# A change to a kernel

A Trainium2 kernel in Tile. Each change is traced through the code before it is run; then its result is given, and at the end why.

## The inputs

From the reference program:

~~~python
D_MODEL = 1024
BATCH = 1
SEQ = 1024
DEPTH = 1
DEC_BATCH = 1
DEC_SEQ = 32
PAST_LEN = 128
CHUNK = 64
N_PAST_CHUNKS = 8
ATT_HEADS = 8
ATT_HEAD_DIM = 64
ATT_WIDTH = ATT_HEADS * ATT_HEAD_DIM
MAX_REL = 256
REL_SIZE = MAX_REL + CHUNK
M_HEADS = 4
M_HEAD_DIM = 128
M_WIDTH = M_HEADS * M_HEAD_DIM
CONV_W = 4
D_FF = -(-8 * D_MODEL // (3 * 256)) * 256
IN_WIDTH = 3 * ATT_WIDTH + 4 * M_WIDTH + 2 * M_HEADS + 2 * D_MODEL
EPS = 1e-6
NEG = -1e30
kernel_name = 'hybrid_stream_bandattn_mlstm_step'
_drawn_inputs = setup_inputs
def setup_inputs(seed: int = 0) -> dict:
    key = jax.random.key(seed)
    ks = jax.random.split(key, 32)
    f32 = jnp.float32
    D = D_MODEL
    def nrm(k, shape, scale):
        return jax.random.normal(k, shape, f32) * scale
    pc = min(N_PAST_CHUNKS * CHUNK, PAST_LEN)
    b_if = jnp.concatenate([
        nrm(ks[14], (DEPTH, M_HEADS), 0.1),
        jnp.linspace(3.0, 6.0, M_HEADS, dtype=f32)[None, :] + nrm(ks[15], (DEPTH, M_HEADS), 0.1),
    ], axis=-1)
    return {
        'x_prompt': nrm(ks[0], (BATCH, SEQ, D), 1.0),
        'x_sample': nrm(ks[1], (DEC_BATCH, DEC_SEQ, D), 1.0),
        'cache_k': nrm(ks[2], (DEPTH, DEC_BATCH, pc, ATT_HEADS, ATT_HEAD_DIM), 1.0),
        'cache_v': nrm(ks[3], (DEPTH, DEC_BATCH, pc, ATT_HEADS, ATT_HEAD_DIM), 1.0),
        'state_conv': nrm(ks[4], (DEPTH, DEC_BATCH, CONV_W - 1, 2 * M_WIDTH), 1.0),
        'state_C': nrm(ks[5], (DEPTH, DEC_BATCH, M_HEADS, M_HEAD_DIM, M_HEAD_DIM), 1.0),
        'state_n': nrm(ks[6], (DEPTH, DEC_BATCH, M_HEADS, M_HEAD_DIM), 1.0),
        'state_m': nrm(ks[7], (DEPTH, DEC_BATCH, M_HEADS), 1.0),
        'c_prompt': nrm(ks[8], (BATCH, D), 1.0),
        'c_sample': nrm(ks[9], (DEC_BATCH, D), 1.0),
        'w_ada': nrm(ks[10], (DEPTH, D, 6 * D), 0.5 * D ** -0.5),
        'b_ada': nrm(ks[11], (DEPTH, 6 * D), 0.02),
        'g_mix': 1.0 + nrm(ks[12], (DEPTH, D), 0.02),
        'w_in': nrm(ks[13], (DEPTH, D, IN_WIDTH), D ** -0.5),
        'b_if': b_if,
        'conv_w': nrm(ks[16], (DEPTH, CONV_W, 2 * M_WIDTH), CONV_W ** -0.5),
        'conv_b': nrm(ks[17], (DEPTH, 2 * M_WIDTH), 0.02),
        'rel_bias': nrm(ks[18], (DEPTH, ATT_HEADS, REL_SIZE), 0.5),
        'mh_gain': 1.0 + nrm(ks[19], (DEPTH, M_WIDTH), 0.02),
        'w_br_att': nrm(ks[20], (DEPTH, ATT_WIDTH, D), ATT_WIDTH ** -0.5),
        'w_br_mlstm': nrm(ks[21], (DEPTH, M_WIDTH, D), M_WIDTH ** -0.5),
        'w_out': nrm(ks[22], (DEPTH, D, D), D ** -0.5),
        'g_ffn': 1.0 + nrm(ks[23], (DEPTH, D), 0.02),
        'w_gate_up': nrm(ks[24], (DEPTH, D, 2 * D_FF), D ** -0.5),
        'w_down': nrm(ks[25], (DEPTH, D_FF, D), D_FF ** -0.5),
        'g_final': 1.0 + nrm(ks[26], (D,), 0.02),
    }
def setup_inputs(seed=0):
    import zlib
    import numpy as np
    out = dict(_drawn_inputs(seed))
    spreads = {}
    factors = {'cache_k': 3.1, 'rel_bias': 4.908, 'mh_gain': 28.668, 'g_ffn': 8.0, 'g_final': 7.47}
    for name, (base, spread) in spreads.items():
        noise = np.random.default_rng([zlib.crc32(name.encode()), seed]).standard_normal(out[name].shape)
        drawn = base * np.exp(spread * noise) if base else spread * noise
        out[name] = jnp.asarray(drawn.astype(out[name].dtype))
    for name, factor in factors.items():
        out[name] = (out[name] * factor).astype(out[name].dtype)
    return out
~~~

## The kernel

This version passes the check below. Parts that the changes do not touch are left out, as marked.

~~~python
from contextlib import ExitStack
import concourse.bass as bass
import concourse.tile as tile
from concourse import mybir
from concourse.masks import make_identity
from concourse._compat import with_exitstack
F32 = mybir.dt.float32
F32R = mybir.dt.float32r
BF16 = mybir.dt.bfloat16
AF = mybir.ActivationFunctionType
ALU = mybir.AluOpType
ENG = mybir.EngineType
PSUM = bass.MemoryType.PSUM
DRAM = bass.MemoryType.DRAM
P = 128
D = 1024
S = 1024
TS = 32
T = S + TS
NT = 352
TILES = [(0, NT), (NT, 2 * NT), (2 * NT, 3 * NT)]
KD = D // P
H = 8
DH = 64
MH = 4
DFF = 2816
NF = DFF // P
EPS = 1e-6
BIG = 1e30
WIN = 640
FLEN = 767
NB = 9
NC = NB * MH
QA, KA, VA, QM, KM, VM, OM, GT, GA, GM = 0, 512, 1024, 1536, 2048, 2560, 3072, 3584, 3592, 4616
R_ADA, R_GMIX, R_GFFN, R_GAIN, R_CW, R_CB, R_C = 0, 48, 56, 64, 68, 100, 108
PASSES = ((0, 0), (1, 0), (0, 1))
def col_segments(lo, hi):
    out = []
    if lo < S:
        out.append((0, lo, min(hi, S)))
    if hi > S:
        out.append((1, max(lo, S), hi))
    return out
class Weights:
    def __init__(self):
        self.blocks = []
        self.loaded = self.split_n = self.done = 0
    def add(self, block):
        self.blocks.append(block)
    def advance(self):
        blocks = self.blocks
        n = len(blocks)
        while self.done < n and blocks[self.done][2] == 0:
            self.done += 1
        while True:
            if self.split_n < min(n, self.done + 2) and self.split_n < self.loaded:
                x = blocks[self.split_n]
                x[3] = x[1](x[3])
                self.split_n += 1
            elif self.loaded < min(n, self.split_n + 3):
                x = blocks[self.loaded]
                x[3] = x[0]()
                self.loaded += 1
            else:
                return
    def use(self, w):
        self.advance()
        assert any(w is x for x in self.blocks[self.done:self.split_n])
        return w[3]
    def used(self, w):
        w[2] -= 1
class Side:
    def __init__(self):
        self.jobs = []
        self.later = []
    def start(self, gen, steps, ticks, delay=0):
        job = [gen, steps / ticks, -delay * steps / ticks]
        self.jobs.append(job)
        return job
    def step(self, job):
        try:
            next(job[0])
            return True
        except StopIteration:
            self.jobs.remove(job)
            return False
    def tick(self):
        for job in list(self.jobs):
            job[2] += job[1]
            while job[2] >= 1.0 and job in self.jobs:
                job[2] -= 1.0
                self.step(job)
    def drain(self, job):
        while job in self.jobs:
            self.step(job)
    def flush(self):
        todo, self.later = self.later, []
        for fn in todo:
            fn()
@with_exitstack
def hybrid_stream_step(
# ... lines 102 to 104 left out
    c_prompt, c_sample, w_ada, b_ada, g_mix, w_in, b_if, conv_w, conv_b, rel_row,
    mh_gain, w_br_att, w_br_mlstm, w_out, g_ffn, w_gate_up, w_down, g_final,
    y_prompt, y_sample, new_k_p, new_v_p, new_conv_p, new_C_p, new_n_p, new_m_p,
    new_k_s, new_v_s, new_conv_s, new_C_s, new_n_s, new_m_s,
    dbg=None,
):
    nc = tc.nc
    dbg = dbg or {}
    pe, act, dve, pool, sp = nc.tensor, nc.scalar, nc.vector, nc.gpsimd, nc.sync
    xp, xs_in = x_prompt[0], x_sample[0]
    w_in, w_ada, w_out, w_down = w_in[0], w_ada[0], w_out[0], w_down[0]
    w_bra, w_brm, w_gu = w_br_att[0], w_br_mlstm[0], w_gate_up[0]
    cp = ctx.enter_context(tc.tile_pool(name="const", bufs=1))
    slots = ctx.enter_context(tc.tile_pool(name="slots", bufs=16))
    wraw = ctx.enter_context(tc.tile_pool(name="wraw", bufs=3))
    wsp = ctx.enter_context(tc.tile_pool(name="wsp", bufs=2))
    tmp = ctx.enter_context(tc.tile_pool(name="tmp", bufs=4))
    dr = ctx.enter_context(tc.tile_pool(name="scratch", bufs=1, space=DRAM))
    mm = ctx.enter_context(tc.tile_pool(name="mm", bufs=3, space=PSUM))
    ps = ctx.enter_context(tc.tile_pool(name="ps", bufs=1, space=PSUM))
# ... lines 125 to 127 left out
    def nm(s):
        uid[0] += 1
        return f"{s}_{uid[0]}"
    def slot(shape, dt=F32):
        return slots.tile(shape, dt, tag="s", name=nm("s"))
    def tmpt(shape=(P, T), dt=F32):
        return tmp.tile(list(shape), dt, tag="t", name=nm("t"))
    def mmt():
        return mm.tile([P, 512], F32, tag="mm", name=nm("mm"))
    def ps_s():
        return ps.tile([P, 1024], F32, tag="S", name=nm("psS"))
    def ps_t():
        return ps.tile([P, 1024], F32, tag="PT", name=nm("psT"))
    def ps_v():
        return ps.tile([P, 512], F32, tag="pv", name=nm("psV"))
    def f(ap):
        return ap.bitcast(F32)
    side = Side()
    W = Weights()
    ident = cp.tile([P, P], F32, name="ident")
    make_identity(nc, ident)
    ones = cp.tile([P, 2], F32, name="ones")
    pool.memset(ones, 1.0)
    mhalf = cp.tile([P, 16], F32, name="mhalf")
    pool.memset(mhalf, -0.5)
    prow = tmpt((P, P))
    sp.dma_start(prow[R_C:R_C + 8], c_prompt.rearrange("o (r c) -> (o r) c", c=P))
    sp.dma_start(prow[R_C + 8:R_C + 16], c_sample.rearrange("o (r c) -> (o r) c", c=P))
    xtok = []
    for i in range(KD):
        if i % 2 == 0:
            xt = slot([P, 2, D])
            xtok += [xt[:, 0], xt[:, 1]]
        sp.dma_start(xtok[i], xp[i * P:(i + 1) * P])
    xsm = slot([TS, D])
    sp.dma_start(xsm, xs_in)
    sp.dma_start(prow[R_ADA:R_ADA + 48], b_ada.rearrange("o (r c) -> (o r) c", c=P))
# ... lines 165 to 169 left out
    NR = R_C + 16
    cols = cp.tile([P, NR], F32, name="cols")
    csil = cp.tile([P, 2, KD], F32, name="csil")
    def param_cols():
        pt = ps_v()
        pe.transpose(pt[:, :NR], prow[:NR], ident[:NR, :NR])
        dve.tensor_copy(cols, pt[:, :NR])
        act.activation(csil, cols[:, R_C:R_C + 16].rearrange("p (c k) -> p c k", c=2), AF.Silu)
    def bc2(ap):
        return ap.unsqueeze(1).to_broadcast([P, 2, KD])
    def bcast_cols(dst, col, widths, base):
        at, i = base, 0
        while i < len(widths):
            pt = mmt()
            o, start = 0, at
            while i < len(widths) and o + widths[i] <= 512:
                n = widths[i]
                pe.matmul(pt[:, o:o + n], col[:n, i:i + 1].to_broadcast([n, P]), ident[:n, :n],
                          start=True, stop=True)
                o += n
                i += 1
            act.activation(dst[:, start:start + o], pt[:, :o], AF.Copy)
            at += o
    ssq = cp.tile([P, NB], F32, name="ssq")
    pool.memset(ssq, 1.0)
    rstd = cp.tile([P, NB], F32, name="rstd")
    xres = dr.tile([KD, P, T], F32, name="xres")
    xTs, xns = [], []
    for j in range(KD):
        if j % 2 == 0:
            xT2 = slot([P, 2, T])
        xTs.append(xT2[:, j % 2])
    was = []
    for k in range(KD - 1):
        wa = slot([P, 2048])
        sp.dma_start(wa, w_ada[k * P:(k + 1) * P, 0:2048])
        was.append(wa)
    def square_sum(i):
        n = P if i < 8 else TS
        src = xtok[i] if i < 8 else xsm
        junk = tmpt((P, D), BF16)
        dve.tensor_tensor_reduce(junk[:n], src, src, 1.0, 0.0, ALU.mult, ALU.add, ssq[:n, i:i + 1])
    def x_transposes(g, j):
        pt = mmt()
        for i in range(4):
            pe.transpose(pt[:, i * P:(i + 1) * P], xtok[g * 4 + i][:, j * P:(j + 1) * P], ident)
        act.activation(xTs[j][:, g * 512:(g + 1) * 512], pt, AF.Copy)
    for g in range(2):
        for i in range(4):
# ... lines 219 to 222 left out
    for j0 in range(0, KD, 4):
        pt = mmt()
        for j in range(j0, j0 + 4):
            pe.transpose(pt[:, (j - j0) * TS:(j - j0 + 1) * TS], xsm[:, j * P:(j + 1) * P], ident[:TS, :TS])
        for j in range(j0, j0 + 4):
            act.activation(xTs[j][:, S:T], pt[:, (j - j0) * TS:(j - j0 + 1) * TS], AF.Copy)
    wa = slot([P, 2048])
    sp.dma_start(wa, w_ada[(KD - 1) * P:, 0:2048])
    was.append(wa)
    param_cols()
    pool.tensor_scalar(ssq, ssq, 1.0 / D, EPS, op0=ALU.mult, op1=ALU.add)
    pool.tensor_tensor(rstd, ssq, mhalf[:, :NB], op=ALU.pow)
    RB = tmpt()
    def normalised(j):
        if j % 2 == 0:
            xn2 = slot([P, 2, T])
            xns.extend([xn2[:, 0], xn2[:, 1]])
        dve.tensor_tensor(xns[j], xTs[j], RB, op=ALU.mult)
# ... lines 241 to 249 left out
    sh1 = cp.tile([P, 2, KD], F32, name="sh1")
    s1 = cp.tile([P, 2, KD], F32, name="s1")
    def first_mod():
        arow = slot([2, 2048])
        act.activation(arow[:, :1024], psA[0][:2], AF.Copy)
        dve.tensor_copy(arow[:, 1024:], psA[1][:2])
        pt = ps_v()
        for b in range(16):
            pe.transpose(pt[:, 2 * b:2 * b + 2], arow[:, b * P:(b + 1) * P], ident[:2, :2])
        p3 = pt[:, :32].rearrange("p (b c) -> p c b", c=2)
        dve.tensor_tensor(sh1, p3[:, :, 0:8], bc2(cols[:, R_ADA:R_ADA + 8]), op=ALU.add)
        dve.tensor_tensor(s1, p3[:, :, 8:16], bc2(cols[:, R_ADA + 8:R_ADA + 16]), op=ALU.add)
        dve.tensor_scalar(s1, s1, 1.0, None, op0=ALU.add)
        dve.tensor_tensor(s1, s1, bc2(cols[:, R_GMIX:R_GMIX + 8]), op=ALU.mult)
    hs = []
    def first_h(j):
        h = slot([P, 2, T], F32R)
        hp = tmpt()
        for c, a, b in col_segments(0, T):
            act.activation(h[:, 0, a:b], xns[j][:, a:b], AF.Identity, bias=sh1[:, c, j:j + 1],
                           scale=s1[:, c, j:j + 1])
            pool.tensor_scalar(hp[:, a:b], xns[j][:, a:b], s1[:, c, j:j + 1], sh1[:, c, j:j + 1],
                               op0=ALU.mult, op1=ALU.add)
        dve.tensor_tensor(h[:, 1], hp, f(h[:, 0]), op=ALU.subtract)
        hs.append(h)
    def weight(parts, nk, uses=3, cuts=1):
        def load():
            raw = wraw.tile([P, KD, P], F32, tag="wraw", name=nm("wraw"))
            k = 0
            for src in parts:
                n = src.shape[0] // P
                sp.dma_start(raw[:, k:k + n], src.rearrange("(k p) c -> p k c", p=P))
                k += n
            return raw
        def split(raw):
            wt = wsp.tile([P, 2, KD, P], F32R, tag="wsp", name=nm("wsp"))
            for c in range(cuts):
                ks = slice(c * nk // cuts, (c + 1) * nk // cuts)
                act.activation(wt[:, 0, ks], raw[:, ks], AF.Copy)
                eng = pool if cuts > 1 else dve
                eng.tensor_tensor(wt[:, 1, ks], raw[:, ks], f(wt[:, 0, ks]), op=ALU.subtract)
            return wt
        return [load, split, uses, None]
    def unit(w, w0, xt, lo, hi, last=True):
        wt = W.use(w)
        pt = mmt()
        n = len(xt)
        for k in range(n):
            for q, (a, b) in enumerate(PASSES):
                pe.matmul(pt[:, :hi - lo], wt[:, a, w0 + k], xt[k][:, b, lo:hi],
                          start=(k == 0 and q == 0), stop=(k == n - 1 and q == 2))
            if k == n // 2:
                side.flush()
            if k % 2 == 1:
                side.tick()
        if last:
            W.used(w)
        return pt[:, :hi - lo]
    def first_units(w):
        wt = W.use(w)
        pts = [mmt() for _ in TILES]
        for k in range(KD):
            first_h(k)
            for pt, (lo, hi) in zip(pts, TILES):
                for q, (a, b) in enumerate(PASSES):
                    pe.matmul(pt[:, :hi - lo], wt[:, a, k], hs[k][:, b, lo:hi],
                              start=(k == 0 and q == 0), stop=(k == KD - 1 and q == 2))
        for _ in TILES:
            W.used(w)
        return [pt[:, :hi - lo] for pt, (lo, hi) in zip(pts, TILES)]
    def split_to(dst, src, lo, hi):
        act.activation(dst[:, 0, lo:hi], src, AF.Copy)
        dve.tensor_tensor(dst[:, 1, lo:hi], src, f(dst[:, 0, lo:hi]), op=ALU.subtract)
    gp_cm = tc.tile_pool(name="gates", bufs=1)
    gp = gp_cm.__enter__()
    att_cm = tc.tile_pool(name="att", bufs=2)
    ap_ = att_cm.__enter__()
    ya_d = dr.tile([4, P, T], F32, name="ya_d")
    rb_d = dr.tile([H, P, FLEN], F32, name="rb_d")
    g_d = dr.tile([16, P, T], F32, name="g_d")
    m_d = dr.tile([NC, P], F32, name="m_d")
    def w_cols(c0):
        return weight([w_in[:, c0:c0 + P]], KD)
    plan = []
    att_q, att_k, att_v, vst_t, kf_t, vf_t = {}, {}, {}, {}, {}, {}
    def k_block(hp):
        w = w_cols(KA + hp * P)
        def run():
            kt = att_k[hp] = slot([P, 2, T], F32R)
            kf = ap_.tile([P, T - 512], F32, tag="kf", name=nm("kf"), bufs=1)
            first = first_units(w) if hp == 0 else None
            for t, (lo, hi) in enumerate(TILES):
                pt = first[t] if hp == 0 else unit(w, 0, hs, lo, hi)
                split_to(kt, pt, lo, hi)
                a = max(lo, 512)
                if a < hi:
                    act.activation(kf[:, a - 512:hi - 512], pt[:, a - lo:], AF.Copy)
            W.advance()
            side.later.append(lambda: k_tail(hp, kf))
        run.w = w
        return run
    def k_tail(hp, kf):
        pt = mmt()
        for i in range(4):
            pe.transpose(pt[:, i * P:(i + 1) * P], kf[:, i * P:(i + 1) * P], ident)
        put_tokens(pt, new_k_p, hp)
        pt = mmt()
        pe.transpose(pt[:TS, :P], kf[:, 512:], ident)
        stg = ap_.tile([P, 4, P], F32, tag="stg", name=nm("stg"), bufs=2)
        dve.tensor_copy(stg[:TS, 0], pt[:TS, :P])
        sp.dma_start(new_k_s[0, 0].rearrange("t h d -> t (h d)")[:, hp * P:(hp + 1) * P], stg[:TS, 0])
    def put_tokens(pt, out, hp):
        stg = ap_.tile([P, 4, P], F32, tag="stg", name=nm("stg"), bufs=2)
        act.activation(stg, pt.rearrange("p (i c) -> p i c", i=4), AF.Copy)
        sp.dma_start(out[0, 0].rearrange("(i p) h d -> p i (h d)", p=P)[:, :, hp * P:(hp + 1) * P], stg)
    def v_block(hp):
        w = w_cols(VA + hp * P)
        def run():
            vf = tmpt()
            for lo, hi in TILES:
                pt = unit(w, 0, hs, lo, hi)
                act.activation(vf[:, lo:hi], pt, AF.Copy)
            W.advance()
            side.later.append(lambda: v_tail(hp, vf))
        run.w = w
        return run
    def v_tail(hp, vf):
        vt = att_v[hp] = slot([P, 2, KD, P], F32R)
        vst = vst_t[hp] = ap_.tile([TS, 2, P], F32R, tag="vst", name=nm("vst"))
        for g in range(2):
# ... lines 380 to 387 left out
        pt = mmt()
        pe.transpose(pt[:TS, :P], vf[:, S:T], ident)
        stg = ap_.tile([P, 4, P], F32, tag="stg", name=nm("stg"), bufs=2)
        dve.tensor_copy(stg[:TS, 0], pt[:TS, :P])
        sp.dma_start(new_v_s[0, 0].rearrange("t h d -> t (h d)")[:, hp * P:(hp + 1) * P], stg[:TS, 0])
        dve.tensor_copy(vst[:, 0], stg[:TS, 0])
        dve.tensor_tensor(vst[:, 1], stg[:TS, 0], f(vst[:, 0]), op=ALU.subtract)
    def q_block(hp):
        w = w_cols(QA + hp * P)
        def run():
            qt = att_q[hp] = slot([P, 2, T], F32R)
            if hp == 0:
                ckv = cache_loads()
            for lo, hi in TILES:
                pt = unit(w, 0, hs, lo, hi)
                act.activation(qt[:, 0, lo:hi], pt, AF.Copy, scale=DH ** -0.5)
                dve.scalar_tensor_tensor(qt[:, 1, lo:hi], pt, DH ** -0.5, f(qt[:, 0, lo:hi]),
                                         op0=ALU.mult, op1=ALU.subtract)
            if hp == 0:
                side.later.append(lambda: cache_kv(ckv))
        run.w = w
        return run
    def gate_block(g, j):
        w = w_cols((GA, GM)[g] + j * P)
        def run():
            raw = tmpt()
            for lo, hi in TILES:
                pt = unit(w, 0, hs, lo, hi)
                act.activation(raw[:, lo:hi], pt, AF.Copy)
            sp.dma_start(g_d[2 * j + g], raw)
        run.w = w
        return run
    ckv_t = []
    def cache_loads():
        ckv = tmpt((P, 2, 512))
        sp.dma_start(ckv[:, 0], cache_k[0, 0].rearrange("t h d -> t (h d)"))
        sp.dma_start(ckv[:, 1], cache_v[0, 0].rearrange("t h d -> t (h d)"))
        sp.dma_start(rb_d, bass.AP(rel_row.tensor, rel_row.offset, [[FLEN, H], [0, P], [1, FLEN]]))
        return ckv
    def cache_kv(ckv):
        t = slot([P, 2, 2, 512], F32R)
        cv, ck = t[:, 0], t[:, 1].rearrange("p s (g t) -> p s g t", g=4)
        pt = mmt()
        for g in range(4):
            pe.transpose(pt[:, g * P:(g + 1) * P], ckv[:, 0, g * P:(g + 1) * P], ident)
        pt4 = pt.rearrange("p (g t) -> p g t", g=4)
        act.activation(ck[:, 0], pt4, AF.Copy)
        dve.tensor_tensor(ck[:, 1], pt4, f(ck[:, 0]), op=ALU.subtract)
        dve.tensor_copy(cv[:, 0], ckv[:, 1])
        dve.tensor_tensor(cv[:, 1], ckv[:, 1], f(cv[:, 0]), op=ALU.subtract)
        ckv_t.extend([ck, cv])
    def rel_bias_tile(h):
        bt = ap_.tile([P, WIN], F32, tag="bias", name=nm("bias"))
        base = rb_d[h]
        sp.dma_start(bt, bass.AP(base.tensor, base.offset + 127, [[FLEN - 1, P], [1, WIN]]))
        pool.memset(bt[0:64, 576:640], -BIG)
        pool.memset(bt[64:128, 0:64], -BIG)
        return bt
    def attention(hp):
# ... lines 447 to 451 left out
        def scores(it):
# ... lines 453 to 458 left out
            st = ap_.tile([P, WIN], F32, tag="st", name=nm("st"), bufs=3)
            mx = ap_.tile([P, 4], F32, tag="mx", name=nm("mx"), bufs=4)
# ... lines 461 to 485 left out
        def normalise(st, mx, n, w):
            dve.reciprocal(mx[:n, 3:4], mx[:n, 2:3])
            pool.tensor_scalar(st[:n, :w], st[:n, :w], mx[:n, 3:4], 1.0, op0=ALU.mult, op1=ALU.mult)
        def transposed(st, n, w):
            pT = ps_t()
            pv = ap_.tile([P, 2, WIN], F32R, tag="pT", name=nm("pT"))
# ... lines 492 to 501 left out
            return pT, pv, cuts
        def low_part(pT, pv, cuts):
            for m, a, b in cuts:
                dve.tensor_tensor(pv[:m, 1, a:b], pT[:m, a:b], f(pv[:m, 0, a:b]), op=ALU.subtract)
# ... lines 506 to 548 left out
    ATT_STEPS = 21
    GT9 = gp.tile([P, NB, 8], F32, name="gates9")
    bif = gp.tile([P, 8], F32, name="bif")
    scol = gp.tile([P, 24], F32, name="scol")
    vms = gp.tile([TS, 2, 2, P + 1], F32, name="vms")
    gw = gp.tile([P, 6, NC], F32, name="gw")
    gt = gp.tile([NC, 7, P], F32, name="gt")
    mrow = gp.tile([1, 4, NC], F32, name="mrow")
    mcol = gp.tile([NC, 2], F32, name="mcol")
    wc = gp.tile([P, 4, NC], F32, name="wc")
    ncv = gp.tile([P, 6, KD], F32, name="ncv")
    tri = gp.tile([P, P], F32, name="tri")
    maskbig = gp.tile([P, P], F32, name="maskbig")
# ... lines 562 to 575 left out
        pt = mmt()
# ... lines 577 to 579 left out
    def vm_block(pr):
        wd = 256 + (8 if pr == 0 else 0)
        def load():
            raw = slot([P, KD, 264])
            sp.dma_start(raw[:, :, :256],
                         w_in[:, VM + pr * 256:VM + (pr + 1) * 256].rearrange("(k p) c -> p k c", p=P))
            if pr == 0:
                sp.dma_start(raw[:, :, 256:264], w_in[:, GT:GT + 8].rearrange("(k p) c -> p k c", p=P))
            return raw
        def split(raw):
            wh, wl = slot([P, KD, 264], F32R), slot([P, KD, 264], F32R)
            act.activation(wh[:, :, :wd], raw[:, :, :wd], AF.Copy)
            dve.tensor_tensor(wl[:, :, :wd], raw[:, :, :wd], f(wh[:, :, :wd]), op=ALU.subtract)
            return wh, wl
# ... lines 594 to 620 left out
    def gcol(i):
        return gw[:, i].rearrange("p (b h) -> p b h", b=NB)
# ... lines 623 to 649 left out
        pt = mmt()
# ... lines 651 to 658 left out
        pt = mmt()
# ... lines 660 to 667 left out
        pt = mmt()
# ... lines 669 to 688 left out
        pt = mmt()
# ... lines 690 to 695 left out
        act.activation(WI, M, AF.Exp, bias=mcol[:, 0:1], scale=-1.0)
# ... lines 697 to 701 left out
        act.activation(WS, cT, AF.Exp, bias=mcol[:, 1:2])
# ... lines 703 to 705 left out
        pt = mmt()
# ... lines 707 to 731 left out
        cuts = ((dst[:, 0:S], 0, S), (dst[:, S:T], S + 3, TS))
# ... lines 733 to 747 left out
    def mlstm(pr):
        mp = mp_t[0]
        h0 = 2 * pr
        for job in conv_jobs + gate_jobs:
            side.drain(job)
        C = mp.tile([P, 2, P + 1], F32, tag="C", name=nm("C"), bufs=3)
# ... lines 754 to 757 left out
        def state_out(C, oc, on):
            for hh in range(2):
                sp.dma_start(oc[0, 0, h0 + hh], C[:, hh, :P])
                sp.dma_start(on[0, 0, h0 + hh:h0 + hh + 1].rearrange("o d -> d o"), C[:, hh, P:P + 1])
        def first(i):
            n = P if i < 8 else TS
            t0 = i * P
            mb = mp.tile([P, 2, P], F32, tag="mb", name=nm("mb"), bufs=3)
# ... lines 766 to 773 left out
            Wt = mp.tile([P, 2, P], F32, tag="W", name=nm("W"), bufs=3)
# ... lines 775 to 779 left out
            kw = mp.tile([P, 2, P], F32, tag="kw", name=nm("kw"))
# ... lines 781 to 785 left out
        def weigh(pa, Wt, n):
            sv = pa[:n, :256].rearrange("p (h t) -> p h t", h=2)[:, :, :n]
            dve.scalar_tensor_tensor(Wt[:n, :, :n], sv, P ** -0.5, Wt[:n, :, :n], op0=ALU.mult, op1=ALU.mult)
        def second(i, Wt, kw, n, t0):
            if i == 8:
                state_out(st["C"], new_C_p, new_n_p)
                C = st["C"] = mp.tile([P, 2, P + 1], F32, tag="C", name=nm("C"), bufs=3)
# ... lines 793 to 795 left out
            C = st["C"]
# ... lines 797 to 806 left out
            num = mp.tile([P, 2, P + 1], F32, tag="num", name=nm("num"), bufs=4)
# ... lines 808 to 811 left out
            Cn = mp.tile([P, 2, P + 1], F32, tag="C", name=nm("C"), bufs=3)
# ... lines 813 to 818 left out
            dn = mp.tile([P, 4, 2], F32, tag="dn", name=nm("dn"), bufs=3)
# ... lines 820 to 823 left out
            sq = mp.tile([P, P], F32, tag="sq", name=nm("sq"))
# ... lines 825 to 830 left out
        def scaled(num, dn, n):
            for hh in range(2):
                dve.tensor_scalar(num[:n, hh, :P], num[:n, hh, :P], dn[:n, 1, hh:hh + 1], dn[:n, 3, hh:hh + 1],
                                  op0=ALU.mult, op1=ALU.mult)
        def third(num, n, t0):
            pt = ps_v()
            for hh in range(2):
                pe.transpose(pt[:, hh * P:hh * P + n], num[:n, hh, :P], ident[:n, :n])
            for hh in range(2):
                act.activation(hT[:, hh, t0:t0 + n], pt[:, hh * P:hh * P + n], AF.Copy,
                               scale=cols[:, R_GAIN + h0 + hh:R_GAIN + h0 + hh + 1])
        a, b, c = {}, {}, {}
        for i in range(NB + 3):
# ... lines 844 to 854 left out
            if 0 <= i - 1 < NB:
                _, Wt, kw, n, t0 = a.pop(i - 1)
                b[i - 1] = second(i - 1, Wt, kw, n, t0) + (n, t0)
            yield
        state_out(st["C"], new_C_s, new_n_s)
    ML_STEPS = 2 * (NB + 3)
    amod2 = cp.tile([P, 4, 2, KD], F32, name="amod2")
    gt1, sh2, s2, gt2 = (amod2[:, i] for i in range(4))
    def ada_rest():
        for ch in range(8):
            ac = tmpt((P, 2, 512))
            for k in range(KD):
                wa = gp.tile([P, 512], F32, tag="wa", name=nm("wa"), bufs=2)
                sp.dma_start(wa, w_ada[k * P:(k + 1) * P, 2 * D + ch * 512:2 * D + (ch + 1) * 512])
                for c in range(2):
                    if k == 0:
                        dve.tensor_scalar(ac[:, c], wa, csil[:, c, 0:1], None, op0=ALU.mult)
                    else:
                        dve.scalar_tensor_tensor(ac[:, c], wa, csil[:, c, k:k + 1], ac[:, c],
                                                 op0=ALU.mult, op1=ALU.add)
                    yield
            pt = mmt()
            for c in range(2):
                for j in range(4):
                    o = c * 4 + j
                    pe.matmul(pt[:, o:o + 1], ac[:, c, j * P:(j + 1) * P], ones[:, 0:1], start=True, stop=True)
            r0 = R_ADA + 2 * KD + ch * 4
            dve.tensor_tensor(amod2[:, ch // 2, :, (ch % 2) * 4:(ch % 2 + 1) * 4],
                              pt[:, :8].rearrange("p (c k) -> p c k", c=2),
                              cols[:, r0:r0 + 4].unsqueeze(1).to_broadcast([P, 2, 4]), op=ALU.add)
            yield
        dve.tensor_scalar(s2, s2, 1.0, None, op0=ALU.add)
        dve.tensor_tensor(s2, s2, bc2(cols[:, R_GFFN:R_GFFN + KD]), op=ALU.mult)
    ADA_STEPS = 136
    om = [None, None]
    ym, ya = [], []
    def om_block(b):
        w = w_cols(OM + b * P)
        def run():
            if b % 2 == 0:
                om[b // 2] = slot([P, 2, T])
            for lo, hi in TILES:
                pt = unit(w, 0, hs, lo, hi)
                act.activation(om[b // 2][:, b % 2, lo:hi], pt, AF.Copy)
        run.w = w
        return run
    def branch_operands():
        for b in range(4):
            o = om[b // 2][:, b % 2]
            act.activation(o, o, AF.Sigmoid)
            dve.tensor_tensor(o, o, hm_n[b // 2][:, b % 2], op=ALU.mult)
            y = slot([P, 2, T], F32R)
            yield
            split_to(y, o, 0, T)
            ym.append(y)
            yield
        if "ym" in dbg:
            for h in range(MH):
                sp.dma_start(dbg["ym"][h], om[h // 2][:, h % 2])
        for b in range(4):
            raw = tmpt()
            sp.dma_start(raw, ya_d[b])
            y = slot([P, 2, T], F32R)
            split_to(y, raw, 0, T)
            ya.append(y)
            yield
    BR_STEPS = 12
    def chain(*gens):
        for g in gens:
            yield from g
    def b_qkv(hp):
        return [k_block(hp), v_block(hp), q_block(hp)]
    gates = [(g, j) for j in range(KD) for g in range(2)]
    def b_gates(a, b):
        return [gate_block(g, j) for g, j in gates[a:b]]
    def mix(a, b):
        out = []
        for i, x in enumerate(a):
            out.append(x)
            out += b[i * len(b) // len(a):(i + 1) * len(b) // len(a)]
        return out
    def open_mls():
        att_cm.__exit__(None, None, None)
        mls_cm = tc.tile_pool(name="mls", bufs=2)
        mp_t.append(mls_cm.__enter__())
        mp_t.append(mls_cm)
    def conv_rows():
        yield
        pt = mmt()
        pe.transpose(pt[:48, :P], ncv, ident)
        ncr = tmpt((48, P))
        dve.tensor_copy(ncr, pt[:48, :P])
        sp.dma_start(new_conv_p[0, 0].rearrange("j (r c) -> (j r) c", c=P), ncr[0:24])
        sp.dma_start(new_conv_s[0, 0].rearrange("j (r c) -> (j r) c", c=P), ncr[24:48])
    nothing = lambda: None
    segs = [
        (nothing, b_qkv(0), None, 0),
        (nothing, mix(b_qkv(1), b_gates(0, 2)), lambda: attention(0), ATT_STEPS),
        (nothing, mix(b_qkv(2), b_gates(2, 4)), lambda: attention(1), ATT_STEPS),
# ... lines 954 to 956 left out
        (open_mls, [vm_block(1), conv_block(2), conv_block(6), conv_block(3), conv_block(7)],
         lambda: mlstm(0), ML_STEPS),
        (nothing, [om_block(b) for b in range(4)] + b_gates(6, 16),
         lambda: chain(mlstm(1), conv_rows(), branch_operands()), ML_STEPS + BR_STEPS + 3),
    ]
    for _, blocks, _, _ in segs:
        for run in blocks:
            W.add(run.w)
    w_merge = [weight([w_bra[:, j * P:(j + 1) * P], w_brm[:, j * P:(j + 1) * P]], KD) for j in range(KD)]
    parts = [TILES[:2], TILES[2:]]
    w_o = [[weight([w_out[:, j * P:(j + 1) * P]], KD, len(p), 3 - len(p)) for j in range(KD)] for p in parts]
    groups = [range(0, 6), range(6, 12), range(12, 17), range(17, 22)]
    w_f, w_d = {}, {}
    for gi, grp in enumerate(groups):
        for fb in grp:
            w_f[fb] = (weight([w_gu[:, fb * P:(fb + 1) * P]], KD),
                       weight([w_gu[:, DFF + fb * P:DFF + (fb + 1) * P]], KD))
        for pi, p in enumerate(parts if gi == len(groups) - 1 else [TILES]):
            for j in range(KD):
                w_d[gi, pi, j] = weight([w_down[grp[0] * P:(grp[-1] + 1) * P, j * P:(j + 1) * P]], len(grp), len(p))
    for w in w_merge + w_o[0] + w_o[1]:
        W.add(w)
    for gi, grp in enumerate(groups):
        for fb in grp:
            W.add(w_f[fb][0])
            W.add(w_f[fb][1])
        for pi in range(2 if gi == len(groups) - 1 else 1):
            for j in range(KD):
                W.add(w_d[gi, pi, j])
    W.advance()
    first_mod()
    for j in range(KD):
        sp.dma_start(xres[j], xTs[j])
    for i, (before, blocks, gen, steps) in enumerate(segs):
        before()
        job = None
        if i == 1:
            ada = side.start(ada_rest(), ADA_STEPS, 400)
        if gen is not None:
            ticks = sum(4 * run.w[2] for run in blocks)
            delay = 13 if i >= 5 else 0
            job = side.start(gen(), steps, ticks - delay - 4, delay)
        for run in blocks:
            run()
        if job:
            side.drain(job)
    side.drain(ada)
    side.flush()
    mp_t[1].__exit__(None, None, None)
    gp_cm.__exit__(None, None, None)
    x2p = ctx.enter_context(tc.tile_pool(name="x2p", bufs=1))
    x2 = [x2p.tile([P, T], F32, name=f"x2_{j}") for j in range(KD)]
    merged = []
    for j in range(KD):
        ga, gm = tmpt(), tmpt()
        sp.dma_start(ga, g_d[2 * j])
        sp.dma_start(gm, g_d[2 * j + 1])
        sp.dma_start(x2[j], xres[j])
        mg = slot([P, 2, T], F32R)
        for lo, hi in TILES:
            act.activation(gm[:, lo:hi], gm[:, lo:hi], AF.Sigmoid)
            act.activation(ga[:, lo:hi], ga[:, lo:hi], AF.Sigmoid)
            pm = unit(w_merge[j], 4, ym, lo, hi, False)
            dve.tensor_tensor(gm[:, lo:hi], pm, gm[:, lo:hi], op=ALU.mult)
            pa = unit(w_merge[j], 0, ya, lo, hi)
            dve.tensor_tensor(ga[:, lo:hi], pa, ga[:, lo:hi], op=ALU.mult)
            dve.tensor_tensor(ga[:, lo:hi], ga[:, lo:hi], gm[:, lo:hi], op=ALU.add)
            split_to(mg, ga[:, lo:hi], lo, hi)
        merged.append(mg)
    ss, rb2 = tmpt(), tmpt()
    h2 = []
    def modulate(j, lo, hi):
        hp = x2p.tile([P, NT], F32, tag="sl", name=nm("hp"), bufs=4)
        for c, a, b in col_segments(lo, hi):
            hv = hp[:, a - lo:b - lo]
            dve.scalar_tensor_tensor(hv, x2[j][:, a:b], s2[:, c, j:j + 1], rb2[:, a:b], op0=ALU.mult, op1=ALU.mult)
            act.activation(h2[j][:, 0, a:b], hv, AF.Identity, bias=sh2[:, c, j:j + 1])
            dve.scalar_tensor_tensor(h2[j][:, 1, a:b], hv, sh2[:, c, j:j + 1], f(h2[j][:, 0, a:b]),
                                     op0=ALU.add, op1=ALU.subtract)
    def second_norm(tiles):
        a0, a1 = tiles[0][0], tiles[-1][1]
        subs = [(a, min(a + P, a1)) for a in range(a0, a1, P)]
        pt = ps_v()
        rs = x2p.tile([P, 2, 8], F32, tag="rs", name=nm("rs"), bufs=2)
        dve.memset(rs[:, 0], 1.0)
        for i, (a, b) in enumerate(subs):
            pe.matmul(pt[:b - a, i:i + 1], ss[:, a:b], ones[:, 0:1], start=True, stop=True)
            dve.tensor_scalar(rs[:b - a, 0, i:i + 1], pt[:b - a, i:i + 1], 1.0 / D, EPS, op0=ALU.mult, op1=ALU.add)
        pool.tensor_tensor(rs[:, 1], rs[:, 0], mhalf[:, :8], op=ALU.pow)
        yield
        bcast_cols(rb2, rs[:, 1], [b - a for a, b in subs], a0)
        yield
        for j in range(KD):
            if len(h2) <= j:
                h2.append(slot([P, 2, T], F32R))
            for lo, hi in tiles:
                modulate(j, lo, hi)
                yield
    for pi, tiles in enumerate(parts):
        if pi == 1:
            job = side.start(second_norm(parts[0]), 18, 24)
        for j in range(KD):
            for lo, hi in tiles:
                pt = unit(w_o[pi][j], 0, merged, lo, hi)
                for c, a, b in col_segments(lo, hi):
                    dve.scalar_tensor_tensor(x2[j][:, a:b], pt[:, a - lo:b - lo], gt1[:, c, j:j + 1], x2[j][:, a:b],
                                             op0=ALU.mult, op1=ALU.add)
                if j == 0:
                    act.activation(ss[:, lo:hi], x2[j][:, lo:hi], AF.Square)
                else:
                    sq = x2p.tile([P, NT], F32, tag="sl", name=nm("sq2"), bufs=4)
                    act.activation(sq, x2[j][:, lo:hi], AF.Square)
                    pool.tensor_tensor(ss[:, lo:hi], ss[:, lo:hi], sq, op=ALU.add)
        if pi == 1:
            side.drain(job)
    if "x2" in dbg:
        for j in range(KD):
            sp.dma_start(dbg["x2"][j], x2[j])
    gB = tmpt((P, D))
    sp.dma_start(gB, bass.AP(g_final.tensor, g_final.offset, [[0, P], [1, D]]))
    def finish(a, b):
        n = b - a
        py = ps_s() if (a // P) % 2 == 0 else ps_t()
        for j in range(KD):
            pe.transpose(py[:n, j * P:(j + 1) * P], x2[j][:, a:b], ident)
        st = x2p.tile([P, 2], F32, tag="fst", name=nm("fst"), bufs=2)
        y = tmpt((P, D))
        act.activation(y[:n], py[:n], AF.Square, accum_out=st[:n, 0:1])
        pool.tensor_scalar(st[:n, 0:1], st[:n, 0:1], 1.0 / D, EPS, op0=ALU.mult, op1=ALU.add)
        pool.tensor_tensor(st[:n, 1:2], st[:n, 0:1], mhalf[:n, 0:1], op=ALU.pow)
        dve.scalar_tensor_tensor(y[:n], py[:n], st[:n, 1:2], gB[:n], op0=ALU.mult, op1=ALU.mult)
        sp.dma_start(y_prompt[0, a:b] if a < S else y_sample[0], y[:n])
    def finish_some(ranges):
        for a, b in ranges:
            finish(a, b)
            yield
    def gate_unit(fb, t):
        lo, hi = t
        pg = unit(w_f[fb][0], 0, h2, lo, hi)
        sl = x2p.tile([P, NT], F32, tag="sl", name=nm("sl"), bufs=4)
        act.activation(sl, pg, AF.Silu)
        return sl
    def up_unit(fb, t, sl, at):
        lo, hi = t
        pu = unit(w_f[fb][1], 0, h2, lo, hi)
        dve.tensor_tensor(sl, pu, sl, op=ALU.mult)
        split_to(at, sl, lo, hi)
    for gi, grp in enumerate(groups):
        acts = []
        for fb in grp:
            at = slot([P, 2, T], F32R)
            if fb == 0:
                job = side.start(second_norm(parts[1]), 10, 14)
                sl = [gate_unit(fb, t) for t in TILES[:2]]
                for t, x in zip(TILES[:2], sl):
                    up_unit(fb, t, x, at)
                side.drain(job)
                up_unit(fb, TILES[2], gate_unit(fb, TILES[2]), at)
            else:
                sl = [gate_unit(fb, t) for t in TILES]
                for t, x in zip(TILES, sl):
                    up_unit(fb, t, x, at)
            acts.append(at)
        last = gi == len(groups) - 1
        for pi, part in enumerate(parts if last else [TILES]):
            if pi == 1:
                job = side.start(finish_some([(i * P, (i + 1) * P) for i in range(5)]), 5, 20)
            for j in range(KD):
                for lo, hi in part:
                    pt = unit(w_d[gi, pi, j], 0, acts, lo, hi)
                    for c, a, b in col_segments(lo, hi):
                        dve.scalar_tensor_tensor(x2[j][:, a:b], pt[:, a - lo:b - lo], gt2[:, c, j:j + 1],
                                                 x2[j][:, a:b], op0=ALU.mult, op1=ALU.add)
            if pi == 1:
                side.drain(job)
    for _ in finish_some([(i * P, (i + 1) * P) for i in range(5, 8)] + [(S, T)]):
        pass
_INS = ["x_prompt", "x_sample", "cache_k", "cache_v", "state_conv", "state_C", "state_n", "state_m",
        "c_prompt", "c_sample", "w_ada", "b_ada", "g_mix", "w_in", "b_if", "conv_w", "conv_b", "rel_bias",
        "mh_gain", "w_br_att", "w_br_mlstm", "w_out", "g_ffn", "w_gate_up", "w_down", "g_final"]
_KV = (1, 1, 512, H, DH)
_OUTS = [(1, S, D), (1, TS, D), _KV, _KV, (1, 1, 3, D), (1, 1, MH, P, P), (1, 1, MH, P), (1, 1, MH),
         (1, 1, TS, H, DH), (1, 1, TS, H, DH), (1, 1, 3, D), (1, 1, MH, P, P), (1, 1, MH, P), (1, 1, MH)]
def kernel(**inputs):
    import numpy as _np
# ... lines 1142 to 1144 left out
    from concourse.bass_utils import run_bass_kernel_spmd as _run
    nc = _bacc.Bacc("TRN2", target_bir_lowering=False, num_devices=1, dynamic_dma_scratch_size=1024)
    arrays, args = {}, []
    for name in _INS:
# ... lines 1149 to 1153 left out
        args.append(nc.dram_tensor(f"in_{name}_dram", a.shape, _mybir.dt.from_np(a.dtype), kind="ExternalInput").ap())
    for i, shape in enumerate(_OUTS):
        args.append(nc.dram_tensor(f"out_{i}_dram", shape, F32, kind="ExternalOutput").ap())
    with _tile.TileContext(nc) as tc:
        hybrid_stream_step(tc, *args)
    r = _run(nc, [arrays], core_ids=[0])
    return tuple(r.results[0][f"out_{i}_dram"] for i in range(len(_OUTS)))
~~~

## The check

Each version is built for the chip and then run in the instruction-level simulator with its race detector on. The run must end, and the outputs must be finite and agree with the reference within bounds. A version can fail by a data race, a semaphore race, a deadlock, NaN or inf, wrong values, a read of memory that it has not written, or a refusal by the build. The simulator fills memory that was never written with NaN and refuses most reads of bytes that still belong to an earlier tile. Tile gives a tile its slot at its first write; tiles of one tag take their slots in the order in which the code first writes them, while other ready work may be reordered; a deadlock over slots is found when the kernel is built. The race detector takes semaphore waits and drains, with what follows from them, as order. Queue order serves between TensorE's matmuls and transposes, except in the row-tile case below; on another engine it does not order a compute instruction's write after an earlier compute instruction's read, whatever the distance. It also counts as data races, when nothing orders them, two engines on one PSUM bank and 32-partition quadrant, reads included; two matmuls from different row tiles of one tiling mode into one bank and quadrant; and two Pool instructions in which different Q7 cores both read or both write the same 16 partitions, the cores being counted from each operand's start partition. A wait on an engine's compute instruction covers its earlier compute instructions. Most reads of SBUF or PSUM bytes last written under another tensor's name are refused, padding included.

## Change 1, to the kernel above

~~~diff
--- before.py
+++ after.py
@@ -45,6 +45,7 @@
     def __init__(self):
         self.blocks = []
         self.loaded = self.split_n = self.done = 0
+        self.ahead = 2
     def add(self, block):
         self.blocks.append(block)
     def advance(self):
@@ -53,7 +54,7 @@
         while self.done < n and blocks[self.done][2] == 0:
             self.done += 1
         while True:
-            if self.split_n < min(n, self.done + 2) and self.split_n < self.loaded:
+            if self.split_n < min(n, self.done + self.ahead) and self.split_n < self.loaded:
                 x = blocks[self.split_n]
                 x[3] = x[1](x[3])
                 self.split_n += 1
@@ -272,7 +273,7 @@
                                op0=ALU.mult, op1=ALU.add)
         dve.tensor_tensor(h[:, 1], hp, f(h[:, 0]), op=ALU.subtract)
         hs.append(h)
-    def weight(parts, nk, uses=3, cuts=1):
+    def weight(parts, nk, uses=3, home=None):
         def load():
             raw = wraw.tile([P, KD, P], F32, tag="wraw", name=nm("wraw"))
             k = 0
@@ -282,12 +283,9 @@
                 k += n
             return raw
         def split(raw):
-            wt = wsp.tile([P, 2, KD, P], F32R, tag="wsp", name=nm("wsp"))
-            for c in range(cuts):
-                ks = slice(c * nk // cuts, (c + 1) * nk // cuts)
-                act.activation(wt[:, 0, ks], raw[:, ks], AF.Copy)
-                eng = pool if cuts > 1 else dve
-                eng.tensor_tensor(wt[:, 1, ks], raw[:, ks], f(wt[:, 0, ks]), op=ALU.subtract)
+            wt = slot([P, 2, KD, P], F32R) if home is slots else wsp.tile([P, 2, KD, P], F32R, tag="wsp", name=nm("wsp"))
+            act.activation(wt[:, 0, :nk], raw[:, :nk], AF.Copy)
+            dve.tensor_tensor(wt[:, 1, :nk], raw[:, :nk], f(wt[:, 0, :nk]), op=ALU.subtract)
             return wt
         return [load, split, uses, None]
     def unit(w, w0, xt, lo, hi, last=True):
@@ -963,15 +961,17 @@
         for run in blocks:
             W.add(run.w)
     w_merge = [weight([w_bra[:, j * P:(j + 1) * P], w_brm[:, j * P:(j + 1) * P]], KD) for j in range(KD)]
-    parts = [TILES[:2], TILES[2:]]
-    w_o = [[weight([w_out[:, j * P:(j + 1) * P]], KD, len(p), 3 - len(p)) for j in range(KD)] for p in parts]
+    parts = [TILES[:1], TILES[1:]]
+    parts_d = [[(0, 396), (396, 792)], [(792, T)]]
+    w_o = [[weight([w_out[:, j * P:(j + 1) * P]], KD, len(p)) for j in range(KD)] for p in parts]
     groups = [range(0, 6), range(6, 12), range(12, 17), range(17, 22)]
     w_f, w_d = {}, {}
     for gi, grp in enumerate(groups):
         for fb in grp:
-            w_f[fb] = (weight([w_gu[:, fb * P:(fb + 1) * P]], KD),
-                       weight([w_gu[:, DFF + fb * P:DFF + (fb + 1) * P]], KD))
-        for pi, p in enumerate(parts if gi == len(groups) - 1 else [TILES]):
+            pool_ = slots if fb == 1 else wsp
+            w_f[fb] = (weight([w_gu[:, fb * P:(fb + 1) * P]], KD, 3, pool_),
+                       weight([w_gu[:, DFF + fb * P:DFF + (fb + 1) * P]], KD, 3, pool_))
+        for pi, p in enumerate(parts_d if gi == len(groups) - 1 else [TILES]):
             for j in range(KD):
                 w_d[gi, pi, j] = weight([w_down[grp[0] * P:(grp[-1] + 1) * P, j * P:(j + 1) * P]], len(grp), len(p))
     for w in w_merge + w_o[0] + w_o[1]:
@@ -1024,37 +1024,50 @@
             split_to(mg, ga[:, lo:hi], lo, hi)
         merged.append(mg)
     ss, rb2 = tmpt(), tmpt()
+    sq_last = {}
     h2 = []
-    def modulate(j, lo, hi):
-        hp = x2p.tile([P, NT], F32, tag="sl", name=nm("hp"), bufs=4)
-        for c, a, b in col_segments(lo, hi):
-            hv = hp[:, a - lo:b - lo]
-            dve.scalar_tensor_tensor(hv, x2[j][:, a:b], s2[:, c, j:j + 1], rb2[:, a:b], op0=ALU.mult, op1=ALU.mult)
-            act.activation(h2[j][:, 0, a:b], hv, AF.Identity, bias=sh2[:, c, j:j + 1])
-            dve.scalar_tensor_tensor(h2[j][:, 1, a:b], hv, sh2[:, c, j:j + 1], f(h2[j][:, 0, a:b]),
-                                     op0=ALU.add, op1=ALU.subtract)
     def second_norm(tiles):
         a0, a1 = tiles[0][0], tiles[-1][1]
-        subs = [(a, min(a + P, a1)) for a in range(a0, a1, P)]
+        subs = [(a, min(a + P, hi)) for lo, hi in tiles for a in range(lo, hi, P)]
         pt = ps_v()
         rs = x2p.tile([P, 2, 8], F32, tag="rs", name=nm("rs"), bufs=2)
         dve.memset(rs[:, 0], 1.0)
         for i, (a, b) in enumerate(subs):
-            pe.matmul(pt[:b - a, i:i + 1], ss[:, a:b], ones[:, 0:1], start=True, stop=True)
-            dve.tensor_scalar(rs[:b - a, 0, i:i + 1], pt[:b - a, i:i + 1], 1.0 / D, EPS, op0=ALU.mult, op1=ALU.add)
+            lo = a - a % NT
+            sq = sq_last[lo]
+            pe.matmul(pt[:b - a, i:i + 1], ss[:, a:b], ones[:, 0:1], start=True, stop=False)
+            pe.matmul(pt[:b - a, i:i + 1], sq[:, a - lo:b - lo], ones[:, 0:1], start=False, stop=True)
+        for n in sorted({b - a for a, b in subs}):
+            for i, (a, b) in enumerate(subs):
+                if b - a == n:
+                    dve.tensor_scalar(rs[:n, 0, i:i + 1], pt[:n, i:i + 1], 1.0 / D, EPS, op0=ALU.mult, op1=ALU.add)
         pool.tensor_tensor(rs[:, 1], rs[:, 0], mhalf[:, :8], op=ALU.pow)
         yield
         bcast_cols(rb2, rs[:, 1], [b - a for a, b in subs], a0)
         yield
-        for j in range(KD):
-            if len(h2) <= j:
-                h2.append(slot([P, 2, T], F32R))
-            for lo, hi in tiles:
-                modulate(j, lo, hi)
+        todo = []
+        for lo, hi in tiles:
+            for j in range(KD):
+                if len(h2) <= j:
+                    h2.append(slot([P, 2, T], F32R))
+                hp = x2p.tile([P, NT], F32, tag="sl", name=nm("hp"), bufs=5)
+                for c, a, b in col_segments(lo, hi):
+                    hv = hp[:, a - lo:b - lo]
+                    dve.scalar_tensor_tensor(hv, x2[j][:, a:b], s2[:, c, j:j + 1], rb2[:, a:b],
+                                             op0=ALU.mult, op1=ALU.mult)
+                    act.activation(h2[j][:, 0, a:b], hv, AF.Identity, bias=sh2[:, c, j:j + 1])
+                if todo:
+                    low(*todo.pop())
+                todo.append((hp, j, lo, hi))
                 yield
+        low(*todo.pop())
+    def low(hp, j, lo, hi):
+        for c, a, b in col_segments(lo, hi):
+            dve.scalar_tensor_tensor(h2[j][:, 1, a:b], hp[:, a - lo:b - lo], sh2[:, c, j:j + 1],
+                                     f(h2[j][:, 0, a:b]), op0=ALU.add, op1=ALU.subtract)
     for pi, tiles in enumerate(parts):
         if pi == 1:
-            job = side.start(second_norm(parts[0]), 18, 24)
+            job = side.start(second_norm(parts[0]), 11, 40)
         for j in range(KD):
             for lo, hi in tiles:
                 pt = unit(w_o[pi][j], 0, merged, lo, hi)
@@ -1064,9 +1077,12 @@
                 if j == 0:
                     act.activation(ss[:, lo:hi], x2[j][:, lo:hi], AF.Square)
                 else:
-                    sq = x2p.tile([P, NT], F32, tag="sl", name=nm("sq2"), bufs=4)
+                    sq = x2p.tile([P, NT], F32, tag="sl", name=nm("sq2"), bufs=5)
                     act.activation(sq, x2[j][:, lo:hi], AF.Square)
-                    pool.tensor_tensor(ss[:, lo:hi], ss[:, lo:hi], sq, op=ALU.add)
+                    if j < KD - 1:
+                        pool.tensor_tensor(ss[:, lo:hi], ss[:, lo:hi], sq, op=ALU.add)
+                    else:
+                        sq_last[lo] = sq
         if pi == 1:
             side.drain(job)
     if "x2" in dbg:
@@ -1093,7 +1109,7 @@
     def gate_unit(fb, t):
         lo, hi = t
         pg = unit(w_f[fb][0], 0, h2, lo, hi)
-        sl = x2p.tile([P, NT], F32, tag="sl", name=nm("sl"), bufs=4)
+        sl = x2p.tile([P, NT], F32, tag="sl", name=nm("sl"), bufs=5)
         act.activation(sl, pg, AF.Silu)
         return sl
     def up_unit(fb, t, sl, at):
@@ -1103,24 +1119,28 @@
         split_to(at, sl, lo, hi)
     for gi, grp in enumerate(groups):
         acts = []
-        for fb in grp:
+        if gi == 0:
+            job = side.start(second_norm(parts[1]), 19, 30)
+            W.ahead = 4
+            acts = [slot([P, 2, T], F32R) for _ in range(2)]
+            for t in TILES:
+                if t is TILES[2]:
+                    W.ahead = 3
+                for fb in range(2):
+                    up_unit(fb, t, gate_unit(fb, t), acts[fb])
+                if t is TILES[1]:
+                    side.drain(job)
+            W.ahead = 2
+        for fb in grp[len(acts):]:
             at = slot([P, 2, T], F32R)
-            if fb == 0:
-                job = side.start(second_norm(parts[1]), 10, 14)
-                sl = [gate_unit(fb, t) for t in TILES[:2]]
-                for t, x in zip(TILES[:2], sl):
-                    up_unit(fb, t, x, at)
-                side.drain(job)
-                up_unit(fb, TILES[2], gate_unit(fb, TILES[2]), at)
-            else:
-                sl = [gate_unit(fb, t) for t in TILES]
-                for t, x in zip(TILES, sl):
-                    up_unit(fb, t, x, at)
+            sl = [gate_unit(fb, t) for t in TILES]
+            for t, x in zip(TILES, sl):
+                up_unit(fb, t, x, at)
             acts.append(at)
         last = gi == len(groups) - 1
-        for pi, part in enumerate(parts if last else [TILES]):
+        for pi, part in enumerate(parts_d if last else [TILES]):
             if pi == 1:
-                job = side.start(finish_some([(i * P, (i + 1) * P) for i in range(5)]), 5, 20)
+                job = side.start(finish_some([(i * P, (i + 1) * P) for i in range(6)]), 6, 20)
             for j in range(KD):
                 for lo, hi in part:
                     pt = unit(w_d[gi, pi, j], 0, acts, lo, hi)
@@ -1129,7 +1149,7 @@
                                                  x2[j][:, a:b], op0=ALU.mult, op1=ALU.add)
             if pi == 1:
                 side.drain(job)
-    for _ in finish_some([(i * P, (i + 1) * P) for i in range(5, 8)] + [(S, T)]):
+    for _ in finish_some([(i * P, (i + 1) * P) for i in range(6, 8)] + [(S, T)]):
         pass
 _INS = ["x_prompt", "x_sample", "cache_k", "cache_v", "state_conv", "state_C", "state_n", "state_m",
         "c_prompt", "c_sample", "w_ada", "b_ada", "g_mix", "w_in", "b_if", "conv_w", "conv_b", "rel_bias",
~~~

### Trace

1. Hunks in order.
- `Weights` gains `ahead = 2`, and `advance` splits up to `done + ahead`.
- `weight` swaps `cuts` for `home`. Split always runs on ACT and DVE, into `wsp` or a `slots` tile.
- `parts` becomes one tile, then two. `parts_d` is (0,396),(396,792) and (792,1056). `w_f[1]` lives in tag `s`.
- `second_norm` gets per-tile `subs`, a two-matmul sum with `sq_last`, tile-outer order, and a delayed `low`.
- The last square is not added into `ss`. Tag `sl` goes to 5 buffers.
- Group 0 runs blocks 0 and 1 tile by tile with `ahead` 4, 3, 2.
- The final down projection uses `parts_d`, with six finishes inside and three after.

2. `wt[:, 0, :nk]` and `wt[:, 1, :nk]` cover all that `unit` reads (`w0 + k < nk`; merge uses 4+3=7 with nk 8; down uses at most 6 or 5). The slot form is 2\*8\*128\*4 = 8192 B, below the 8448 B of `[P,2,T]`. A `slots` tile gets its name from `name=nm("s")` inside `slot`. Operands stay in SBUF, legal on ACT and DVE. No printed caller passes a `cuts` value any more.

3. Weight window. Number f00=0, f01=1, f10=2, f11=3, f20=4, f21=5. In the last `w_o[1]` block, `ahead` 2 leaves only f00 split. The first `gate_unit(0, TILES[0])` calls `use`: done=0, so f01 goes to `wsp` (buffer of `w_o[1][7]`, whose matmuls are already written) and f10, f11 go to tag `s`. Each raw load is three past the split count, matching `wraw` bufs=3. Through tiles 0 and 1 each count falls 3→1 and done stays 0. All four stay in `blocks[0:4]`, so the assert holds.

4. Does an early split overwrite f00 or wait on it for ever? At tile 2 `ahead` is 3. Gate 0: 4<3 false. Up 0: done=1, 4<4 false. Gate 1: done=2, 4<5, f20 takes the buffer of f00, finished. Up 1: done=3, 5<6, f21 takes that of f01, finished. Then `ahead`=2, done=4, split_n=6: f20 is in `blocks[4:6]`. Every wait points at earlier work.

5. Tag `s` has 16 slots. During `w_o[1]`: 8 `merged` plus 8 `h2`. Afterwards `merged` is free, since its last reader is the last `w_o[1]` unit. First writes then run f10, f11, acts[0], acts[1], then blocks 2 to 5: 8+2+6 = 16 even if f10 and f11 never left. They leave, and the next group starts with room. No cycle.

6. `subs`: part 0 gives (0,128),(128,256),(256,352). Part 1 gives 352, 480, 608..704, 704, 832, 960..1056, six columns for an 8-wide `rs`. `lo = a - a % NT`: 608-256=352; 960-256=704. Keys exist in `sq_last`, set at j=7. `sq[:, a-lo:b-lo]` reaches at most 352. `ss` holds j=0..6 and the second matmul adds j=7, so the sum is whole.

7. Does `start=True` on column i+1 spoil column i? It clears bits over the bank and written quadrants, not data (the Trainium skill's PSUM page). Each pair is adjacent, so its second matmul finds its own column's bits set; earlier columns are closed. DVE reads exactly `pt[:n, i]`. Tile orders PE and DVE on this bank. Rows 96 to 127 of short columns stay 1.0 from the memset, so `pow` is finite.

8. `bcast_cols` for part 1: widths 128,128,96,128 make 480, then 128,96 make 224; destinations 352..832 and 832..1056. Two `mm` buffers plus the open unit's one makes three; the second needs the preceding unit's `pt` released by its ACT or DVE consumer, which depends on no broadcast. For part 0, 352 fits one bank.

9. Are `h2` columns written before read? Part 0: 10 yields plus the ending call, drained after the loop, including the last `low`. So `TILES[0]` units are safe. Part 1 runs at 19/30 = 0.633 per tick, and the drain comes only after `TILES[1]` units. Steps: 1 sums, 2 broadcast, 3..10 the high parts of j=0..7 for (352,704), each with the preceding `low`; step 11 does tile (704,1056) j=0 and `low` for j=7 of (352,704).

10. Four units at 8 k-steps give 4 ticks each, 16 ticks before `TILES[1]`: 10.13, so ten steps. At that point only `h2[7][:, 1, 352:704]` is missing. In the first `TILES[1]` unit, tick 17 (k=1) gives 10.77 and tick 18 (k=3) gives 11.4: step 11 writes it. The matmuls reading `xt[7]` are issued at k=7, after k=3. k=0..3 read indices whose lows came in steps 4 to 7. The margin is four k-steps, and Tile sees the write first and makes PE wait.

11. Tile (704,1056) finishes by `side.drain(job)` after `TILES[1]`: 18 yields plus the last call, 19, before `TILES[2]`.

12. Tag `sl`, 5 buffers. `sq_last[352]` and `sq_last[704]` live until step 1, tick 2 (1.27) of the first gate unit, before its `sl` exists. `sq_last[0]` is read at tick 4 of the first `w_o[1]` unit (4\*0.275=1.1), when j=0 has made no `sq`. Later one `hp` pending in `todo`, one new `hp`, and one `sq` or `sl` stay within five. `low` is bound before any generator step, and its offsets match the high write; segment (1,1024,1056) uses sh2 column 1.

13. `tmp`: `ss`, `rb2`, `gB`, and one for `y`, four buffers; no new user.

14. SBUF bytes at the end: slots 135168, wraw 12288, wsp 16384, tmp 17024, x2 33792, sl 5\*1408=7040, rs 128, fst 64 padded: 221888. Printed const, padded to 32 B: ident 512, ones 32, mhalf 64, cols 512, csil 64, ssq 64, rstd 64, sh1 64, s1 64, amod2 256 = 1696. Total 223584 against 229376 less the 1024 scratch = 228352; about 4,700 remain. Any unprinted const tile already coexists with the other pools, and growth here is 1408. PSUM stays 3+2+2+1 banks.

15. Down projection: `w_d` counts are 2 and 1 over `parts_d`, matching the loops. Width 396 fits the 512-column bank. (792,1056) splits at 1024. Finishes 0 to 5 reach column 768, below 792, so those `x2` columns are final; 6, 7 and (1024,1056) follow everything. The job's seventh call comes from the drain. Earlier groups keep `TILES` and count 3.

16. Group loop: `grp[len(acts):]` is range(2,6) for group 0 and the full range elsewhere. acts[0] and acts[1] receive all three tiles through `split_to`. `t is TILES[...]` holds, as the loop yields those objects.

17. Removed Pool subtracts in the `w_o` split: DVE now writes the same bytes under the same tile, so Tile's tracking carries the waits. Left-out parts (`attention`, `conv_block` and others) are untouched by these hunks.

18. Forecast: no fault was found. The riskiest new access is the k=7 read of `h2[7][:, 1, 352:704]`; it is closed by `low(*todo.pop())` at tick 18, k=3, in the same unit. Residual doubt lies in the space total and scheduling of slots. The version is expected to pass.

Verdict before the run: it passes the check (chance of passing: 87 in 100).

### Result

The version passed the check.

## Why change 1 passed

A near version deadlocked:

~~~text
DeadlockException: Deadlock detected!
Tile wsp_1336_10507 (needed by I-10508, InstActivation from kernel.py::287) is waiting for a slot of tag 'wsp' of pool 'wsp' (bufs=2); all of that tag's slots are held by wsp_1329_10442, wsp_1332_10475.
Tile wraw_1337_10510 (needed by I-10511, InstDMACopy from kernel.py::282) is waiting for a slot of tag 'wraw' of pool 'wraw' (bufs=3); all of that tag's slots are held by wraw_1294_10073, wraw_1330_10445, wraw_1333_10478.
Tile mm_1344_10595 (needed by I-10596, InstMatmult from kernel.py::297) is waiting for a slot of tag 'mm' of pool 'mm' (bufs=3); all of that tag's slots are held by mm_1338_10512, mm_1340_10541, mm_1342_10568.
[cut]
~~~

From that version to this one:

~~~diff
--- before.py
+++ after.py
@@ -1125,4 +1125,6 @@
             acts = [slot([P, 2, T], F32R) for _ in range(2)]
             for t in TILES:
+                if t is TILES[2]:
+                    W.ahead = 3
                 for fb in range(2):
                     up_unit(fb, t, gate_unit(fb, t), acts[fb])
~~~

The tightest place is the weight window in `up_unit(1, TILES[2])`. Blocks 2 and 3 (fb 1) lived in `slots`, so `W.ahead = 4` was safe while blocks 0 to 3 were in use. Blocks 4 onward all need `wsp`, which has two buffers. `W.ahead = 3` at `TILES[2]` keeps them at two: with done=2 block 4 is split, with done=3 block 5, and 6<6 then stops.

Without that line, `ahead` stays 4: block 4 is split at done=1, block 5 at done=2 and block 6 at done=3. Counting `nm` calls on from `wsp_1329` for block 4 gives `wsp_1332` for block 5 and `wsp_1336` for block 6: the message's two holders and its waiter. Block 6's `act.activation(wt[:, 0, :nk], ...)` is I-10508 and waits for block 4 to be released. The Silus of fb 2 come later on ACT and stay behind it. On DVE, block 6's subtract needs that activation's output, and up(1)'s `dve.tensor_tensor(sl, pu, sl, op=ALU.mult)`, the one reader of `mm_1338`, comes after the subtract and stays behind it; the message's three `mm` holders bear this out. So `mm_1338` (up 1), `mm_1340` and `mm_1342` (gates of fb 2) are never emptied. `mm_1344`, the third gate unit and the last reader of block 4, gets no bank: a cycle. The waiting `wraw_1337` follows from it.

The rule is in the code's `bufs=2` and in `tc.manual_schedule`, which keeps ACT and DVE in the order in which the code writes their instructions, and the message shows the cycle. It was found while building, so nothing reached a chip.

The trace in hindsight. Step 4 decided it: its counts 4<3, 4<4, 4<5 and 5<6 are exactly what the added line produces, and with 4 in its place the last test becomes 6<7. Step 3 supplied the starting state, done=0 with four blocks split. Step 18 named the `h2[7]` read as riskiest; the near run shows the weight window was the closer edge. The pass settles the doubts kept in step 18 about the space total and slot scheduling, including step 14's unprinted const tiles. Apart from the `tmp` figure in step 14, no step rested its result on a left-out line.

To carry over. When a prefetch window is widened because some blocks live in another pool, recount at each `advance` how many live or prefetched blocks need the small pool, especially at the last uses, where the window slides past the relocated blocks.
